# A change to a kernel

A Trainium2 kernel in Tile. Each change is traced through the code before it is run; then its result is given, and at the end why.

## The inputs

From the reference program:

~~~python
D_MODEL = 1024
BATCH = 1
SEQ = 1024
DEPTH = 2
N_MIXERS = 2
RMS_EPS = 1e-6
ROPE_THETA = 10000.0
Q_BLOCK = 128
MAX_POS_OFFSET = 4096
DA_HEADS = 8
DA_QK_DIM = 64
DA_V_DIM = 2 * DA_QK_DIM
DA_WIDTH = DA_HEADS * DA_V_DIM
MLA_HEADS = 8
MLA_Q_LORA = 384
MLA_KV_LORA = 256
MLA_NOPE = 128
MLA_ROPE = 64
MLA_V = 128
MLA_WIDTH = MLA_HEADS * MLA_V
MLA_IN = MLA_Q_LORA + MLA_KV_LORA + MLA_ROPE + MLA_WIDTH
DEPTH_2 = 1
HEAD_DIM = 64
A_GROUPS = 4
A_WIDTH = A_GROUPS * HEAD_DIM
CHUNK = 128
B_HEADS = 6
B_WIDTH = B_HEADS * HEAD_DIM
DIL_PAIRS = ((128, 1), (512, 4), (2048, 16))
C_HEADS_PER_GROUP = 2
C_GROUPS = len(DIL_PAIRS)
C_HEADS = C_GROUPS * C_HEADS_PER_GROUP
C_WIDTH = C_HEADS * HEAD_DIM
C_DILATIONS = tuple(d for (w, d) in DIL_PAIRS for _ in range(C_HEADS_PER_GROUP))
N_OFFSETS = DIL_PAIRS[0][0] // DIL_PAIRS[0][1] + 1
MIX_WIDTH = A_WIDTH + B_WIDTH + C_WIDTH
IN_WIDTH = 2 * A_WIDTH + 3 * B_WIDTH + 3 * C_WIDTH
D_FF = 2816
CONV_WIDTH = 3
EPS = 1e-6
def setup_inputs(seed=0):
    out = dict(first_inputs(seed))
    for name, value in second_inputs(seed + 1).items():
        if name != "x":
            out[name + "_2"] = value
    return out
def setup_inputs(seed=0):
    import zlib
    import numpy as np
    out = dict(_drawn_inputs(seed))
    spreads = {}
    factors = {'norm_g0': 5.215,
     'lam_q1': 125.824,
     'lam_k1': 64.0,
     'lam_q2': 8.0,
     'lam_k2': 8.0,
     'subln_g': 5.964,
     'ada_b1': 4.129,
     'norm_g1': 8.0,
     'q_a_norm_g': 8.0,
     'kv_a_norm_g': 8.0,
     'g_sgu_2': 5.542,
     'conv_b_2': 4.265,
     'b_sp_2': 2.851}
    for name, (base, spread) in spreads.items():
        noise = np.random.default_rng([zlib.crc32(name.encode()), seed]).standard_normal(out[name].shape)
        drawn = base * np.exp(spread * noise) if base else spread * noise
        out[name] = __import__('jax').numpy.asarray(drawn.astype(out[name].dtype))
    for name, factor in factors.items():
        out[name] = (out[name] * factor).astype(out[name].dtype)
    return out
~~~

## The kernel

This version passes the check below. Parts that the changes do not touch are left out, as marked.

~~~python
import math
from contextlib import ExitStack
from itertools import chain
import concourse.bass as bass
import concourse.tile as tile
from concourse import mybir
from concourse.masks import make_identity
F32 = mybir.dt.float32
F32R = mybir.dt.float32r
I32 = mybir.dt.int32
AF = mybir.ActivationFunctionType
ALU = mybir.AluOpType
AX = mybir.AxisListType.X
PSUM = bass.MemoryType.PSUM
DRAM = bass.MemoryType.DRAM
S = 1024
D = 1024
EPS = 1e-6
BIG = 1e30
ZMAX = 41.0
HP_A = HP_M = HP_C = HP_B = 0
LEAD = 0
ROPE_INV = [10000.0 ** (-i / 32.0) for i in range(32)]
SBUF_TAGS = {
# ... lines 25 to 38 left out
}
def alternate(a, b):
    for _ in a:
        next(b, None)
        yield
    yield from b
def drain(g):
    for _ in g:
        pass
def ahead(tc, gen, offset):
    if not offset:
        yield from gen
        return
    while True:
        with tc.high_priority(offset):
            x = next(gen, drain)
        if x is drain:
            return
        yield x
def some(g, n):
    for _ in range(n):
        if next(g, drain) is drain:
            return
        yield
def merge(main, fill):
    for _ in range(LEAD):
        next(fill, None)
    for _ in main:
        next(fill, None)
    drain(fill)
def pace(main, total, early, fill, n):
    w = done = 0
    for x in main:
        w += x or 1
        if next(early, 0) == 0:
            while done < n * w / total:
                next(fill, None)
                done += 1
    drain(early)
    drain(fill)
class Net:
    def __init__(self, ctx, tc, a, stop=None):
        self.tc, self.nc, self.a, self.stop = tc, tc.nc, a, stop
        self.pools = {
            t: ctx.enter_context(tc.tile_pool(name=f"p_{t}", bufs=n)) for t, (_, n) in SBUF_TAGS.items()
        }
        self.cst = ctx.enter_context(tc.tile_pool(name="cst", bufs=1))
        self.sm = ctx.enter_context(tc.tile_pool(name="sm", bufs=4))
        self.ps_s = ctx.enter_context(tc.tile_pool(name="ps_s", bufs=2, space=PSUM))
        self.ps_m = ctx.enter_context(tc.tile_pool(name="ps_m", bufs=2, space=PSUM))
        self.dr = ctx.enter_context(tc.tile_pool(name="dr", bufs=1, space=DRAM))
        self.n = 0
        self.mod = {}
    def t(self, tag, shape, dt=F32):
        self.n += 1
        return self.pools[tag].tile(shape, dt, tag=tag, name=f"{tag}_{self.n}")
    def pm(self, shape=(128, 512), tag="m"):
        self.n += 1
        return self.ps_m.tile(list(shape), F32, tag=tag, name=f"{tag}_{self.n}")
    def pS(self, shape=(128, 1024)):
        self.n += 1
        return self.ps_s.tile(list(shape), F32, tag="s", name=f"s_{self.n}")
    def c(self, shape, name, dt=F32):
        return self.cst.tile(shape, dt, tag=name, name=name)
    def small(self, cols, tag):
        self.n += 1
        bufs = {"nm": 3, "sum": 4, "lse": 2, "ld": 1, "al": 2, "ss": 1}[tag]
        return self.sm.tile([128, cols], F32, tag=tag, name=f"{tag}_{self.n}", bufs=bufs)
    def scratch(self, shape, name):
        return self.dr.tile(shape, F32, tag=name, name=name)
    def lo(self, lo, src, hi, eng=None):
        (eng or self.nc.vector).tensor_sub(lo, src, hi.bitcast(F32))
    def wblock(self, src, k, m, lo_eng=None):
        return self.wload([src], k, m, lo_eng)
    def wload(self, srcs, k, m, lo_eng=None):
# ... lines 114 to 127 left out
        return [(hi[:, i], lo[:, i]) for i in range(k)]
    def mm3(self, out, ws, rs, start=True, stop=True):
        n, last = 0, 3 * len(ws) - 1
        for (wh, wl), (rh, rl) in zip(ws, rs):
            for l, r in ((wh, rh), (wh, rl), (wl, rh)):
                self.nc.tensor.matmul(out, l, r, start=start and n == 0, stop=stop and n == last)
                n += 1
# ... lines 135 to 169 left out
        ps = self.pm((128, 128))
        nc.tensor.transpose(ps[:, 0:off], rows[0:off], self.ident[0:off, 0:off])
        cols = self.c([128, width], tile_name)
# ... lines 173 to 175 left out
    def mask_tile(self, name, op, pattern, mult):
        nc = self.nc
        m = self.t("t2", [128, 128])
        nc.gpsimd.memset(m, 0.0)
        nc.gpsimd.affine_select(m, m, pattern, op, -BIG, base=0, channel_multiplier=mult)
        out = self.c([128, 128], name, F32R)
        nc.scalar.copy(out, m)
        return out
    def rope_tables(self, nme):
# ... lines 185 to 212 left out
        self.tc.keep_in_program_order(nc.scalar.preload_act_table_set("natural_log_exp_and_others"))
    def sigmoid(self, sg, z, src):
        nc = self.nc
        nc.scalar.activation(sg, src, AF.Abs)
        nc.scalar.activation(sg, sg, AF.Exp, scale=-1.0)
        nc.scalar.activation(sg, sg, AF.Ln, bias=1.0)
        nc.vector.scalar_tensor_tensor(sg, z, 0.0, sg, ALU.min, ALU.subtract)
        nc.scalar.activation(sg, sg, AF.Exp)
    def silu_small(self, src, n, name):
        nc = self.nc
        out = self.c([128, n], name)
        t = self.small(n, "ss")
        self.sigmoid(t, src, src)
        nc.vector.tensor_mul(out, src, t)
        return out
# ... lines 228 to 261 left out
    def scale_col(self, g, scale, name):
        out = self.c([128, g.shape[1]], name)
        self.nc.vector.scalar_tensor_tensor(out, scale, 1.0, g, ALU.add, ALU.mult)
        return out
    def stat_acc(self, acc, x, gcol=None, first=False, eng=None):
        nc = self.nc
        if first:
            nc.scalar.activation(acc, x, AF.Square, scale=1.0 if gcol is None else gcol)
            return
        sq = self.t("tf", [128, 512])
        nc.scalar.activation(sq, x, AF.Square, scale=1.0 if gcol is None else gcol)
        (eng or nc.gpsimd).tensor_add(acc, acc, sq)
    def stat_sum(self, acc):
        nc = self.nc
        hi = self.t("t2", [128, 512], F32R)
        nc.scalar.copy(hi, acc)
        lo = self.t("tf", [128, 512], F32R)
        self.lo(lo, acc, hi)
        ps = self.pm()
        nc.tensor.matmul(ps, self.ones_r, hi, start=True, stop=False)
        nc.tensor.matmul(ps, self.ones_r, lo, start=False, stop=True)
        return ps
    def rsqrt_mean(self, out, sums, dim):
        nc = self.nc
        nc.scalar.activation(out, sums, AF.Ln, scale=1.0 / dim, bias=self.eps)
        nc.scalar.activation(out, out, AF.Exp, scale=-0.5)
        return out
    def stat_end(self, acc, dim):
        return self.rsqrt_mean(acc, self.stat_sum(acc), dim)
    def new_xt(self, tags):
        n = 8 // len(tags)
        tiles = [self.t(tag, [128, n, 512]) for tag in tags]
        return tiles, [t[:, i] for t in tiles for i in range(n)]
    def move_xt(self, xs, half, tiles, store):
        n = 8 // len(tiles)
        for g, t in enumerate(tiles):
            ap = xs[g * n * 128:(g + 1) * n * 128, half * 512:(half + 1) * 512].rearrange("(c p) t -> p c t", p=128)
            if store:
                self.nc.sync.dma_start(ap, t)
            else:
                self.nc.sync.dma_start(t, ap)
# ... lines 303 to 322 left out
    def load_x(self):
        nc, a = self.nc, self.a
        toks = []
        for i in range(8):
            tk = self.t(("kk", "qq")[i // 4], [128, 1024])
            nc.sync.dma_start(tk, a["x"][0, i * 128:(i + 1) * 128, :])
            toks.append(tk)
        return toks
    def turn_x(self, toks):
# ... lines 332 to 335 left out
        for half in range(2):
# ... lines 337 to 354 left out
        return res
    def proj(self, ws, hts, half, rows=128):
        ps = self.pm(tag="f")
        self.mm3(ps[0:rows], ws, hts[half])
        return ps
# ... lines 360 to 376 left out
    def qk_rope(self, w, qcol, kcol, hts, perm=1):
        nc = self.nc
        ws = []
# ... lines 380 to 397 left out
        for half in range(2):
# ... lines 399 to 407 left out
            for s in range(2):
                if perm == 1:
                    qt[s].append(self.t("qq", [128, 2, 512], F32R))
                for d in range(2):
                    for i in range(2):
# ... lines 413 to 418 left out
                        else:
                            pp = lambda x: x.rearrange("p (r i) -> p r i", r=perm)
                            hs = slice(half * n, half * n + n)
                            self.move(pp(kk[s][r])[:, :, hs], pp(ksrc))
                            for hl in range(2):
                                self.move(pp(qt[s][hl][r])[:, :, hs], pp(qsrc[:, hl]))
            yield
        if perm == 1:
# ... lines 427 to 430 left out
    def move(self, dst, src):
        self.nc.sync.dma_start(dst.bitcast(F32), src.bitcast(F32))
    def score(self, ps, q, j, kk, ks, stop=True):
        nc = self.nc
        nc.tensor.matmul(ps, q(0, j), kk[:, ks], start=True, stop=False)
        nc.tensor.matmul(ps, q(1, j), kk[:, ks], start=False, stop=stop)
    def v_tiles(self, w, cols, k, rs, perm=1, pair=False):
        nc = self.nc
        ws = self.wblock(w[:, cols:cols + 128], k, 128)
        v = self.t("v", [128, 8, 2, 2, 64] if pair else [128, 2, 8, 128], F32R)
        if perm > 1:
            vt = self.t("z", [128, S])
            n = 512 // perm
            for half in range(2):
                ps = self.proj(ws, rs, half)
                dst = vt.rearrange("p (r i) -> p i r", r=perm)[:, half * n:half * n + n, :]
                nc.scalar.copy(dst, ps.rearrange("p (i r) -> p i r", r=perm))
                yield
        for half in range(2):
            if perm == 1:
                ps = self.proj(ws, rs, half)
                src = self.t("tf", [128, 512])
                nc.scalar.copy(src, ps)
            else:
                src = vt[:, half * 512:half * 512 + 512]
            ps = self.pm((128, 4, 128), "f")
            for i in range(4):
                nc.tensor.transpose(ps[:, i], src[:, i * 128:i * 128 + 128], self.ident)
            ks = slice(4 * half, 4 * half + 4)
            if pair:
                src = ps.rearrange("p k (e d) -> p k e d", e=2)
                hi, lo = v[:, ks, :, 0, :], v[:, ks, :, 1, :]
            else:
                src, hi, lo = ps, v[:, 0, ks], v[:, 1, ks]
            nc.scalar.copy(hi, src)
            self.lo(lo, src, hi)
            if perm == 1:
                yield
        return v
    def silu_block(self, w, cols, hts, box):
        nc = self.nc
        ws = self.wblock(w[:, cols:cols + 128], 8, 128)
        z = self.t("z", [128, S])
        box.append(z)
        for half in range(2):
            zh = z[:, half * 512:half * 512 + 512]
            ps = self.proj(ws, hts, half)
            sg = self.t("tf", [128, 512])
            nc.scalar.copy(zh, ps)
            self.sigmoid(sg, zh, ps)
            nc.gpsimd.tensor_mul(zh, zh, sg)
            yield
    def exp_row(self, ps, scale):
        nc = self.nc
        nm = self.small(1, "nm")
        nc.vector.reduce_max(nm, ps, axis=AX, negate=True)
        nc.vector.tensor_scalar_mul(nm, nm, scale)
        e = self.t("e", [128, S])
        sm = self.small(1, "sum")
        nc.scalar.activation(e, ps, AF.Exp, bias=nm, scale=scale, accum_out=sm)
        nc.vector.reciprocal(sm, sm)
        return e, sm
    def pt_new(self, n=4):
        return [self.t("pt", [128, 4, 512], F32R) for _ in range(n)]
    def pt_fill(self, pts, p, slot, ktiles):
        nc = self.nc
        qs = slice(slot * 128, slot * 128 + 128)
        for g in range((ktiles + 3) // 4):
            n = min(4, ktiles - 4 * g)
            ps = self.pm((128, 4, 128))
            for i in range(n):
                kt = 4 * g + i
                nc.tensor.transpose(ps[:, i], p[:, kt * 128:(kt + 1) * 128], self.ident)
            hi, lo = pts[2 * g][:, 0:n, qs], pts[2 * g + 1][:, 0:n, qs]
            nc.scalar.copy(hi, ps[:, 0:n])
            self.lo(lo, ps[:, 0:n], hi)
    def pv(self, v, pts):
        ps = self.pm()
        self.mm3(ps, [(v[:, 0, k], v[:, 1, k]) for k in range(8)],
                 [(pts[2 * (k // 4)][:, k % 4], pts[2 * (k // 4) + 1][:, k % 4]) for k in range(8)])
        return ps
    def out_proj(self, w, ots, gcol, xs_in, xs_out, half, tags, stats, accs, box):
        nc = self.nc
        tiles, xt = self.new_xt(tags)
        box += [tiles, xt]
        self.move_xt(xs_in, half, tiles, False)
        for n in range(8):
            ws = self.wblock(w[:, n * 128:(n + 1) * 128], 8, 128)
            ps = self.pm(tag="f")
            self.mm3(ps, ws, ots)
            nc.vector.scalar_tensor_tensor(xt[n], ps, gcol[:, n:n + 1], xt[n], ALU.mult, ALU.add)
            for acc, gc in zip(accs, stats):
                self.stat_acc(acc, xt[n], None if gc is None else gc[:, n:n + 1], first=n == 0, eng=nc.vector)
            yield
        if xs_out is not None:
            self.move_xt(xs_out, half, tiles, True)
    def keep_o(self, o):
        t = self.t("h4", [128, 2, 512], F32R)
        self.nc.scalar.copy(t[:, 0], o)
        self.lo(t[:, 1], o, t[:, 0])
        return t[:, 0], t[:, 1]
    def put_o(self, o, od, c, half, ots):
        if ots is None:
            self.nc.sync.dma_start(od[c, :, half * 512:half * 512 + 512], o)
        else:
            ots[half][c] = self.keep_o(o)
    def load_o(self, od, half, cs, ots, fac=None):
        nc = self.nc
        sl = slice(half * 512, half * 512 + 512)
        for c in cs:
            raw = self.t("tf", [128, 512])
            nc.sync.dma_start(raw, od[c, :, sl])
            if fac is not None and c >= 5:
# ... lines 544 to 550 left out
            if c % 2:
                yield
    def last_head(self, att, w0, w1, early, loads, proj, hold=0):
        w = done = 0
        for x in att:
# ... lines 556 to 568 left out
        for _ in proj:
            next(loads[1], None)
        drain(loads[1])
    def da_attention(self, h, kk, q, box, od, ots=None):
        nc = self.nc
        def end(o, half):
            nc.vector.tensor_mul(o, o, box[1][:, half * 512:half * 512 + 512])
            self.put_o(o, od, h, half, ots)
        for half in range(2):
# ... lines 578 to 602 left out
    def lambdas(self):
        nc, a = self.nc, self.a
        lam = []
        for i in (1, 2):
            ta, tb = self.t("t2", [128, 64]), self.t("t2", [128, 64])
            nc.sync.dma_start(ta, a[f"lam_q{i}"].rearrange("(o n) -> o n", o=1).to_broadcast([128, 64]))
            nc.sync.dma_start(tb, a[f"lam_k{i}"].rearrange("(o n) -> o n", o=1).to_broadcast([128, 64]))
            nc.vector.tensor_mul(ta, ta, tb)
            l = self.c([128, 1], f"lam{i}")
            nc.vector.reduce_sum(l, ta, axis=AX)
            nc.scalar.activation(l, l, AF.Exp)
            lam.append(l)
        lam_init = 0.8 - 0.6 * math.exp(0.0)
        self.neglam = self.c([128, 1], "neglam")
        nc.vector.tensor_sub(self.neglam, lam[1], lam[0])
        nc.vector.tensor_scalar_add(self.neglam, self.neglam, -lam_init)
        self.subg = self.c([128, 1], "subg")
        nc.vector.tensor_scalar_mul(self.subg, self.col["subln_g"], 1.0 - lam_init)
    def layer0(self):
# ... lines 622 to 629 left out
        (tiles0, xt0, rr0), (tiles1, xt1, rr1) = self.turn_x(toks)
        drain(mods((1, "scale0"), ()))
        acol = self.scale_col(self.col["norm_g0"], self.mod["scale0"], "acol0")
        space = [self.t("z", [128, 2, 512]), self.t("z", [128, 2, 512]), self.t("v", [128, 4, 512])]
        scaled = [t[:, i] for t in space for i in range(t.shape[1])]
        for c in range(8):
            nc.vector.scalar_tensor_tensor(scaled[c], xt0[c], acol[:, c:c + 1], rr0, ALU.mult, ALU.mult)
        drain(mods((0, "shift0"), (1, 3, 5)))
        shift = self.mod["shift0"]
        hts = [self.make_h(xt0, rr0, acol, shift, scaled), self.make_h(xt1, rr1, acol, shift)]
        xs0 = self.scratch([D, S], "xs0")
        for half, tiles in enumerate((tiles0, tiles1)):
            self.move_xt(xs0, half, tiles, True)
        if self.stop == "h0":
            return self.dump_h(hts)
        od = self.scratch([8, 128, S], "od0")
        w = a["w_in0"]
        def qk(h, box):
            box.append((yield from self.qk_rope(w, h * 128, 1024 + h * 128, hts)))
        def v(h, box):
            box.append((yield from self.v_tiles(w, 2048 + h * 128, 8, hts)))
        def z(h, box):
            yield from self.silu_block(w, 3072 + h * 128, hts, box)
        box = []
        drain(qk(0, box))
        self.lambdas()
        self.columns("cols_b", 56, ["b_ada_2", "final_norm_g"])
        self.columns("cols_c", 62, ["g_mix_2", "g_ffn_2", "g_sgu_2", "conv_b_2"])
        late = chain(
            self.modulation(cs, a["ada_w0"], self.col["ada_b0"], [(2, "gate0")]),
            self.modulation(cs, a["ada_w1"], self.col["ada_b1"], [(1, "scale1"), (0, "shift1"), (2, "gate1")]))
        for h in range(7):
            (kq,), box, b2 = box, [], []
            fill = alternate(chain(v(h, b2), qk(h + 1, box), z(h, b2)), some(late, 4 if h else 8))
            merge(ahead(self.tc, self.da_attention(h, *kq, b2, od), HP_A), fill)
        drain(late)
        (kq,), b2 = box, []
        self.xs1 = self.scratch([D, S], "xs1")
        ots = [[None] * 8, [None] * 8]
        acc = self.t("z", [128, 2, 512])
        xbox = [[], []]
        proj = [
            self.out_proj(a["w_out0"], ots[half], self.mod["gate0"], xs0, self.xs1, half, tags, [None], [acc[:, half]],
                          xbox[half])
            for half, tags in enumerate((("kk", "kk", "ab", "ab"), ("pt", "pt")))]
        self.last_head(
            self.da_attention(7, *kq, b2, od, ots), 4, 4, chain(v(7, b2), z(7, b2)),
            [self.load_o(od, half, range(7), ots[half]) for half in range(2)], proj[0])
        acol = self.scale_col(self.col["norm_g1"], self.mod["scale1"], "acol1")
        res = []
        for half in range(2):
            drain(proj[half])
            res.append(self.make_h(xbox[half][1], self.stat_end(acc[:, half], D), acol, self.mod["shift1"]))
        return res
    def lora_norm(self, w, c0, n, dim, gcol, hts, tags):
        nc = self.nc
        accs = [self.t("t2", [128, 512]) for _ in range(2)]
        raws = []
        for b in range(n):
            ws = self.wblock(w[:, c0 + b * 128:c0 + (b + 1) * 128], 8, 128)
            raw = self.t("e", [128, S])
            for half in range(2):
                ps = self.proj(ws, hts, half)
                r = raw[:, half * 512:half * 512 + 512]
                nc.vector.tensor_copy(r, ps)
                self.stat_acc(accs[half], r, first=b == 0)
            raws.append(raw)
        rrs = [self.stat_end(acc, dim) for acc in accs]
        out = [[], []]
        for b in range(n):
            for half in range(2):
                x = self.t("tf", [128, 512])
                nc.vector.scalar_tensor_tensor(
                    x, raws[b][:, half * 512:half * 512 + 512], gcol[:, b:b + 1], rrs[half], ALU.mult, ALU.mult)
                t = self.t(tags[(2 * b + half) % len(tags)], [128, 2, 512], F32R)
                nc.scalar.copy(t[:, 0], x)
                self.lo(t[:, 1], x, t[:, 0])
                out[half].append((t[:, 0], t[:, 1]))
        return out
    def mla_kpe(self, w, c0, hts, kd):
        nc = self.nc
        ws = self.wload([w[:, c0:c0 + 64]] * 2, 8, 128)
        kpe = self.t("e", [128, S], F32R)
        for half in range(2):
            sl = slice(half * 512, half * 512 + 512)
            ps = self.proj(ws, hts, half)
            t = self.t("tf", [128, 512])
            nc.scalar.copy(t, ps)
# ... lines 718 to 754 left out
    def split_psum(self, ps, dst):
        self.nc.scalar.copy(dst[:, 0], ps)
        self.lo(dst[:, 1], ps, dst[:, 0])
    def mla_head(self, h, wq, wkv, qa, ckv, qpe, box):
        nc = self.nc
        ws = self.wblock(wq[:, h * 192:h * 192 + 128], 3, 128)
        qn = []
        for half in range(2):
            t = self.t("h4", [128, 2, 512], F32R)
            self.split_psum(self.proj(ws, qa, half), t)
            qn.append(t)
            yield
        qp = []
        for hl in range(2):
            t = self.t("h4", [128, S], F32R)
            nc.sync.dma_start(t.bitcast(F32), qpe[h, hl:hl + 1].to_broadcast([2, 64, S]))
            qp.append(t)
        ws = self.wblock(wkv[:, h * 256:h * 256 + 128], 2, 128)
        kn = []
        for half in range(2):
            t = self.t("h4", [128, 2, 512], F32R)
            self.split_psum(self.proj(ws, ckv, half), t)
            kn.append(t)
            yield
        box += [qn, qp, kn]
    def mla_v(self, h, wkv, ckv, box):
        box.append((yield from self.v_tiles(wkv, h * 256 + 128, 2, ckv)))
    def mla_attention(self, h, qn, qp, kn, vbox, kpe, zd, od, ots=None):
        nc = self.nc
        scale = 192.0 ** -0.5
        for half in range(2):
            pts = self.pt_new()
            z = self.t("t2", [128, 512])
            nc.sync.dma_start(z, zd[h, :, half * 512:half * 512 + 512])
            for slot in range(4):
                qi = half * 4 + slot
                ql = slice(slot * 128, slot * 128 + 128)
                qs = slice(qi * 128, qi * 128 + 128)
                ps = self.pS()
                for kh in range(2):
                    ks = slice(kh * 512, kh * 512 + 512)
                    o = ps[:, ks]
                    q, k = qn[half], kn[kh]
                    nc.tensor.matmul(o, q[:, 0, ql], k[:, 0], start=True, stop=False)
                    nc.tensor.matmul(o, q[:, 0, ql], k[:, 1], start=False, stop=False)
                    nc.tensor.matmul(o, q[:, 1, ql], k[:, 0], start=False, stop=False)
                    nc.tensor.matmul(o, qp[0][:, qs], kpe[:, ks], start=False, stop=False)
                    nc.tensor.matmul(o, qp[1][:, qs], kpe[:, ks], start=False, stop=True)
                e, r = self.exp_row(ps, scale)
                nc.gpsimd.tensor_scalar(e, e, r, 1.0, ALU.mult, ALU.mult)
                self.pt_fill(pts, e, slot, 8)
                yield
            ps = self.pv(vbox[0], pts)
            o = self.t("t2", [128, 512])
            nc.vector.tensor_mul(o, ps, z)
            self.put_o(o, od, h, half, ots)
    def layer1(self, hts):
        nc, a = self.nc, self.a
        w = a["w_in1"]
        self.sgn = self.c([128, 1], "sgn")
        for r in range(4):
            nc.vector.memset(self.sgn[32 * r:32 * r + 32], -1.0 if r % 2 == 0 else 1.0)
        zd = self.scratch([8, 128, S], "zd")
        def zp():
            for h in range(8):
                box = []
                yield from self.silu_block(w, 704 + h * 128, hts, box)
                nc.sync.dma_start(zd[h], box[0])
        zg = zp()
        kd = self.scratch([128, S], "kd")
        qa = self.lora_norm(w, 0, 3, 384, self.col["q_a_norm_g"], hts, ("kk", "kk", "ab"))
        ckv = self.lora_norm(w, 384, 2, 256, self.col["kv_a_norm_g"], hts, ("qq",))
        qpe = self.scratch([8, 2, 64, S], "qpe")
        for g in (self.mla_kpe(w, 640, hts, kd), self.mla_qpe(a["w_q_b"], qa, qpe)):
            for _ in g:
                next(zg)
                next(zg)
        drain(zg)
        kpe = self.t("h4", [128, S], F32R)
        nc.sync.dma_start(kpe.bitcast(F32), kd)
        od = self.scratch([8, 128, S], "od1")
        cs2 = self.silu_small(self.col["c_2"], 8, "c2_act")
        mods = self.modulation(
            cs2, a["w_ada_2"][0], self.col["b_ada_2"],
            [(1, "scale_m"), (0, "shift_m"), (2, "gate_m"), (4, "scale_f"), (3, "shift_f"), (5, "gate_f")],
            "z", "tb", 1024)
        def head(h, box):
            return self.mla_head(h, a["w_q_b"], a["w_kv_b"], qa, ckv, qpe, box)
        box = []
        drain(head(0, box))
        for h in range(7):
            cur, box, vbox = box, [], []
            fill = alternate(chain(self.mla_v(h, a["w_kv_b"], ckv, vbox), head(h + 1, box)), some(mods, 4))
            merge(ahead(self.tc, self.mla_attention(h, *cur, vbox, kpe, zd, od), HP_M), fill)
        drain(mods)
        m2 = self.mod
        for nme in ("gate_m", "gate_f"):
# ... lines 852 to 860 left out
        xbox = [[], []]
        proj = [
            self.out_proj(a["w_out1"], ots[half], m2["gate1"], self.xs1, None, half, tags, [None, fg],
                          [accs[half][:, 0], accs[half][:, 1]], xbox[half])
            for half, tags in enumerate((("kk",) * 4, ("pt", "pt")))]
        self.last_head(
            self.mla_attention(7, *cur, vbox, kpe, zd, od, ots), 4, 4, self.mla_v(7, a["w_kv_b"], ckv, vbox),
            [self.load_o(od, half, range(7), ots[half]) for half in range(2)], proj[0], 3)
        hts = []
        for half in range(2):
            drain(proj[half])
            tiles, xt = xbox[half]
            acc, accg = accs[half][:, 0], accs[half][:, 1]
            sums, sums_g = self.stat_sum(acc), self.stat_sum(accg)
            rr = self.rsqrt_mean(acc, sums, D)
            rr2 = self.t("tf", [128, 512])
            nc.vector.tensor_mul(rr2, rr, rr)
            nc.vector.tensor_mul(accg, sums_g, rr2)
            rf = self.rsqrt_mean(accg, accg, D)
            nc.vector.tensor_mul(rf, rf, rr)
            hts.append(self.make_h(xt, rf, acol_f, m2["shift_m"]))
            for c in range(8):
                nc.vector.scalar_tensor_tensor(xt[c], xt[c], fg[:, c:c + 1], rr, ALU.mult, ALU.mult)
# ... lines 884 to 886 left out
        return hts
    def plain_block(self, w, c0, hts):
        ws = self.wblock(w[:, c0:c0 + 128], 8, 128)
        for half in range(2):
            yield self.proj(ws, hts, half)
    def gelu(self, ps, dst):
        nc = self.nc
        c1 = 2.0 * math.sqrt(2.0 / math.pi)
        nc.scalar.copy(dst, ps)
        t = self.t("tf", [128, 512])
        nc.scalar.activation(t, ps, AF.Square)
        nc.vector.tensor_scalar(t, t, 0.044715 * c1, c1, ALU.mult, ALU.add)
        nc.vector.tensor_mul(t, t, dst)
        sg = self.t("tf", [128, 512])
        self.sigmoid(sg, t, t)
        nc.gpsimd.tensor_mul(dst, dst, sg)
    def mixer_a(self, w, hts, od):
        nc, a = self.nc, self.a
        wsp = self.t("e", [128, 4, 128])
        nc.sync.dma_start(wsp, a["w_sp_2"][0].rearrange("g t s -> t g s"))
        nc.gpsimd.affine_select(wsp, wsp, [[0, 4], [-1, 128]], ALU.is_ge, 0.0, base=0, channel_multiplier=1)
        ps = self.pm((128, 4, 128))
        for g in range(4):
            nc.tensor.transpose(ps[:, g], wsp[:, g], self.ident)
        wt = self.t("e", [128, 2, 512], F32R)
        self.split_psum(ps.rearrange("p g t -> p (g t)"), wt)
        bsp = self.t("t2", [128, 2, 128])
        for g in range(4):
            nc.sync.dma_start(
                bsp[64 * (g % 2):64 * (g % 2) + 64, g // 2], a["b_sp_2"][0, g:g + 1].to_broadcast([64, 128]))
        for b in range(2):
            v = self.t("kk", [128, 2, 8, 64])
            vt = self.t("z", [128, S])
            for half, ps in enumerate(self.plain_block(w, 256 + b * 128, hts)):
                self.gelu(ps, vt[:, half * 512:half * 512 + 512])
                yield
            for half in range(2):
                ps = self.pm((128, 4, 128))
                for i in range(4):
                    nc.tensor.transpose(ps[:, i], vt[:, (4 * half + i) * 128:(4 * half + i + 1) * 128], self.ident)
                nc.scalar.copy(v[:, :, 4 * half:4 * half + 4].rearrange("p e n c -> p n e c"),
                               ps.rearrange("p n (e c) -> p n e c", e=2))
            v3 = v.rearrange("p g n c -> p (g n) c")
            sq = self.t("ab", [128, 16, 64])
            nc.scalar.activation(sq, v3, AF.Square)
            rr = self.t("t2", [128, 16])
            nc.vector.reduce_sum(rr, sq, axis=AX)
            nc.scalar.activation(rr, rr, AF.Ln, scale=1.0 / 64, bias=self.eps)
            nc.scalar.activation(rr, rr, AF.Exp, scale=-0.5)
            nc.vector.tensor_mul(v3, v3, rr.rearrange("p (a o) -> p a o", o=1).to_broadcast([128, 16, 64]))
            vf = v.rearrange("p g n c -> p g (n c)")
            vh, vl = self.t("kk", [128, 2, 512], F32R), self.t("ab", [128, 2, 512], F32R)
            nc.scalar.copy(vh, vf)
            self.lo(vl, vf, vh)
            m = self.t("ab", [128, 8, 2, 64])
            for g in range(2):
                gs = slice((2 * b + g) * 128, (2 * b + g + 1) * 128)
                ps = self.pm(tag="f")
                self.mm3(ps, [(wt[:, 0, gs], wt[:, 1, gs])], [(vh[:, g], vl[:, g])])
                nc.vector.tensor_copy(m[:, :, g], ps.rearrange("p (n c) -> p n c", n=8))
            u = self.t("z", [128, S])
            for half, ps in enumerate(self.plain_block(w, b * 128, hts)):
                self.gelu(ps, u[:, half * 512:half * 512 + 512])
                yield
            for half in range(2):
                ps = self.pm((128, 4, 128))
                for i in range(4):
                    nc.tensor.transpose(ps[:, i], m[:, 4 * half + i].rearrange("p g c -> p (g c)"), self.ident)
                y = self.t("tf", [128, 4, 128])
                nc.vector.scalar_tensor_tensor(
                    y, ps, self.col["g_sgu_2"][:, b:b + 1], bsp[:, b:b + 1].to_broadcast([128, 4, 128]),
                    ALU.mult, ALU.add)
                y = y.rearrange("p n t -> p (n t)")
                nc.vector.tensor_mul(y, y, u[:, half * 512:half * 512 + 512])
                nc.sync.dma_start(od[b, :, half * 512:half * 512 + 512], y)
    def mixer_b_qk(self, w, p, hts, box):
        nc = self.nc
        wq, wk = (self.wblock(w[:, c0 + p * 128:c0 + p * 128 + 128], 8, 128) for c0 in (512, 896))
        kk = [self.t("kk", [128, S], F32R) for _ in range(2)]
        qt = [[], []]
        for half in range(2):
            ab = []
            for ws, scale in ((wq, 0.125), (wk, 1.0)):
                ps = self.proj(ws, hts, half)
                t = self.t("ab", [128, 2, 512], F32R)
                nc.scalar.activation(t[:, 0], ps, AF.Copy, scale=scale)
                nc.vector.scalar_tensor_tensor(t[:, 1], ps, scale, t[:, 0].bitcast(F32), ALU.mult, ALU.subtract)
                ab.append(t)
                yield
            for e in range(2):
                es = slice(64 * e, 64 * e + 64)
                qt[e].append(self.t("qq", [128, 2, 512], F32R))
                for d in range(2):
                    r = slice(64 * d, 64 * d + 64)
                    self.move(kk[e][r, half * 512:half * 512 + 512], ab[1][es, d])
                    self.move(qt[e][half][r], ab[0][es])
        qf = [lambda hl, j, e=e: qt[e][j // 4][:, hl, (j % 4) * 128:(j % 4) * 128 + 128] for e in range(2)]
        box += [kk, qf]
    def mixer_v(self, w, cols, hts, perm, box):
        box.append((yield from self.v_tiles(w, cols, 8, hts, perm=perm, pair=True)))
    def fold(self, ps, y, e):
        nc = self.nc
        a0, b0 = 64 * e, 64 * (1 - e)
        t = self.t("t2", [128, 512])
        nc.scalar.copy(t[a0:a0 + 64], ps[b0:b0 + 64])
        yv = y[a0:a0 + 64]
        tv, pv = t[a0:a0 + 64], ps[a0:a0 + 64]
        if len(yv.shape) == 3:
            tv, pv = (x.rearrange("p (r i) -> p r i", r=yv.shape[1]) for x in (tv, pv))
        nc.vector.tensor_add(yv, pv, tv)
    def mixer_b_attention(self, p, kk, q, vbox, od, ots=None):
        nc = self.nc
        for half in range(2):
            y = self.t("t2", [128, 512])
            for e in range(2):
                pts = self.pt_new(2 + 2 * half)
                for slot in range(4):
                    qi = 4 * half + slot
                    wd = (qi + 1) * 128
                    qs = slice(qi * 128, wd)
                    ps = self.pS()
                    for k0 in range(0, wd, 512):
                        ks = slice(k0, min(wd, k0 + 512))
                        last = wd <= k0 + 512
                        self.score(ps[:, ks], q[e], qi, kk[e], ks, stop=not last)
                        if last:
                            nc.tensor.matmul(ps[:, qs], self.ident_r, self.off_b, start=False, stop=True)
                    zs = ps[:, 0:wd]
                    u = self.t("e", [128, S])[:, 0:wd]
                    nc.vector.tensor_scalar_min(u, zs, ZMAX)
                    nc.scalar.activation(u, u, AF.Exp)
                    stay = self.t("tb", [128, S])[:, 0:wd]
                    nc.scalar.activation(stay, u, AF.Ln, bias=1.0)
                    nc.vector.tensor_tensor_scan(
                        stay[:, ::-1], self.ones1.to_broadcast([128, wd]), stay[:, ::-1], 0.0, ALU.mult, ALU.add)
                    nc.scalar.activation(stay, stay, AF.Exp, scale=-1.0)
                    nc.gpsimd.tensor_mul(u, u, stay)
                    self.pt_fill(pts, u, slot, qi + 1)
                    yield qi + 1
                o = self.pm()
                v = vbox[0]
                nk = 4 * half + 4
                for kt in range(nk):
                    q0 = max(0, kt - 4 * half) * 128
                    for hl in range(2):
                        nc.tensor.matmul(
                            o[:, q0:512], v[:, kt, e].rearrange("p l d -> p (l d)"),
                            pts[2 * (kt // 4) + hl][:, kt % 4, q0:512],
                            start=kt == 0 and hl == 0, stop=kt == nk - 1 and hl == 1)
                self.fold(o, y, e)
            self.put_o(y, od, 2 + p, half, ots)
    def mixer_c_qk(self, w, g, d, hts, box):
        box += yield from self.qk_rope(w, 1664 + g * 128, 2048 + g * 128, hts, perm=d)
    def mixer_c_attention(self, g, d, kk, q, vbox, lse, od):
# ... lines 1041 to 1044 left out
        for e in range(2):
            stat = self.small(16, "lse")
            for half in range(2):
# ... lines 1048 to 1082 left out
                for a_ in range(np_):
# ... lines 1084 to 1090 left out
                    self.lo(pt[:, 1, sl], tp[:, sl], pt[:, 0, sl])
                    pts.append(pt)
                v = vbox[0]
                for i, j in enumerate(js):
                    todo = [(a_, hl) for a_ in range(np_) if i in parts[a_] for hl in range(2)]
                    for n, (a_, hl) in enumerate(todo):
                        kt = j - (np_ - 1 - a_)
                        nc.tensor.matmul(o[:, i * 128:i * 128 + 128], v[:, kt, e].rearrange("p l d -> p (l d)"),
# ... lines 1099 to 1132 left out
        nc.vector.tensor_sub(lg, lg, bc(mx))
        nc.scalar.activation(lg, lg, AF.Exp)
        sm = self.small(16, "al")
        nc.vector.reduce_sum(sm, lv, axis=AX)
        nc.vector.reciprocal(sm, sm)
        nc.vector.tensor_mul(lg, lg, bc(sm))
        nc.vector.tensor_mul(l[:, 0], l[:, 0], l[:, 1])
        nc.sync.dma_start(fac.rearrange("h (p j) -> p h j", j=8), l[:, 0])
    def mixers(self, hts):
        nc, a = self.nc, self.a
        w = a["w_in_2"][0]
        od = self.scratch([8, 128, S], "od2")
        self.od2 = od
        lse, fac = self.scratch([2, 6, S], "lse"), self.scratch([6, S], "fac")
        dil = (1, 4, 16)
        def qk(i, box):
            return self.mixer_c_qk(w, i, dil[i], hts, box) if i < 3 else self.mixer_b_qk(w, i - 3, hts, box)
        vcol = lambda i: 2432 + i * 128 if i < 3 else 1280 + (i - 3) * 128
        self.off_b = self.mask_tile("off_b", ALU.is_gt, [[-1, 128]], 1)
        ma = self.mixer_a(w, hts, od)
        box = []
        drain(qk(0, box))
        for i in range(5):
            cur, box, vbox = box, [], []
            vgen = self.mixer_v(w, vcol(i), hts, dil[i] if i < 3 else 1, vbox)
            nxt = qk(i + 1, box)
            if i < 3:
                att = self.mixer_c_attention(i, dil[i], *cur, vbox, lse, od)
                drain(vgen)
                if i == 0:
                    drain(ma)
                merge(ahead(self.tc, att, HP_C), nxt)
            else:
                att = self.mixer_b_attention(i - 3, *cur, vbox, od)
                pace(ahead(self.tc, att, HP_B), 72, vgen, nxt, 4)
            if i == 2:
                self.alphas_c(lse, fac)
        self.columns("cols_a", 88, ["conv_w0", "conv_w1"])
        self.columns("cols_b", 56, ["conv_w2"])
        m2 = self.mod
        acol = self.scale_col(self.col["g_ffn_2"], m2["scale_f"], "acol3")
        self.xs3 = self.scratch([D, S], "xs3") if self.stop else None
        ots = [[None] * 8, [None] * 8]
        acc = self.t("z", [128, 2, 512])
        xbox = [[], []]
        proj = [
            self.out_proj(a["w_out_2"][0], ots[half], m2["gate_m"], self.xs2, self.xs3, half, tags, [None],
                          [acc[:, half]], xbox[half])
            for half, tags in enumerate((("kk", "kk", "ab", "ab"), ("pt", "pt")))]
        cs = (0, 1, 2, 3, 5, 6, 7)
        cur, vbox = box, []
        self.last_head(
            self.mixer_b_attention(2, *cur, vbox, od, ots), 20, 52, self.mixer_v(w, vcol(5), hts, 1, vbox),
            [self.load_o(od, half, cs, ots[half], fac) for half in range(2)], proj[0])
        hts = []
        for half in range(2):
            drain(proj[half])
            hts.append(self.make_h(xbox[half][1], self.stat_end(acc[:, half], D), acol, m2["shift_f"]))
        return hts, [x[1] for x in xbox]
    def conv(self, ps, j):
        nc = self.nc
        col = lambda i: self.col[f"conv_w{i}"][:, j:j + 1]
        t = self.t("e", [128, S])
        nc.scalar.activation(t, ps, AF.Identity, scale=col(2), bias=self.col["conv_b_2"][:, j:j + 1])
        for i, sh in ((1, 1), (0, 2)):
            nc.vector.scalar_tensor_tensor(t[:, sh:], ps[:, 0:S - sh], col(i), t[:, sh:], ALU.mult, ALU.add)
        return t
    def ffn(self, hts, xts):
        nc, a = self.nc, self.a
        w = a["w_up_2"][0]
        nb = 22
        acts = []
        def up(b):
            ts = []
            for j in (b, nb + b):
                ws = self.wblock(w[:, j * 128:(j + 1) * 128], 8, 128)
                ps = self.pS()
                for half in range(2):
                    self.mm3(ps[:, half * 512:half * 512 + 512], ws, hts[half])
                ts.append(self.conv(ps, j))
            g, v = ts
            nc.scalar.activation(g, g, AF.Silu)
            nc.gpsimd.tensor_mul(g, g, v)
            tag = ("kk", "qq", "pt", "qq", "pt")[b % 5]
            if tag == "pt":
                pair = self.t(tag, [128, 2, S], F32R)
                hi, lo = pair[:, 0], pair[:, 1]
            else:
                hi, lo = self.t(tag, [128, S], F32R), self.t(tag, [128, S], F32R)
            nc.scalar.copy(hi, g)
            self.lo(lo, g, hi)
            acts.append((hi, lo))
        sizes = [4, 4, 3, 3, 3]
        b, g0 = 0, 0
        for k in sizes:
            while b < g0 + 5:
                up(b)
                b += 1
            self.down(g0, k, acts, xts, (0, 1))
            g0 += k
        while b < nb:
            up(b)
            b += 1
        for half in range(2):
# ... lines 1237 to 1239 left out
    def down(self, g0, k, acts, xts, halves):
# ... lines 1241 to 1244 left out
        for n2 in range(4):
            ws = self.wblock(wd[r0:r0 + k * 128, n2 * 256:(n2 + 1) * 256], k, 256)
            for n in (2 * n2, 2 * n2 + 1):
                wn = [tuple(x[:, (n % 2) * 128:(n % 2) * 128 + 128] for x in p) for p in ws]
                for half in halves:
                    sl = slice(half * 512, half * 512 + 512)
                    ps = self.pm(tag="f")
                    self.mm3(ps, wn, [(h[:, sl], l[:, sl]) for h, l in acts[g0:g0 + k]])
                    xc = xts[half][n]
                    nc.vector.scalar_tensor_tensor(xc, ps, gate[:, n:n + 1], xc, ALU.mult, ALU.add)
# ... lines 1255 to 1277 left out
    def dump_h(self, hts):
        nc = self.nc
        for half in range(2):
            for c in range(8):
                t = self.t("t2", [128, 512])
                nc.vector.tensor_add(t, hts[half][c][0].bitcast(F32), hts[half][c][1].bitcast(F32))
                nc.sync.dma_start(self.a["out"][0, c * 128:(c + 1) * 128, half * 512:half * 512 + 512], t)
    def dump_x(self, xs):
        self.nc.sync.dma_start(self.a["out"][0], xs)
# ... lines 1287 to 1289 left out
        hts = self.layer0()
# ... lines 1291 to 1296 left out
        hts = self.layer1(hts)
# ... lines 1298 to 1301 left out
        hts, xts = self.mixers(hts)
# ... lines 1303 to 1309 left out
def body(tc, a, stop=None):
    with ExitStack() as ctx:
        Net(ctx, tc, a, stop).run()
_INS = [
# ... lines 1314 to 1318 left out
def kernel(**inputs):
# ... lines 1320 to 1325 left out
    given["inv4"] = np.tile(np.array(ROPE_INV, np.float32), 4).reshape(128, 1)
    for n, v in given.items():
        arrays[f"in_{n}_dram"] = v
        aps[n] = nc.dram_tensor(f"in_{n}_dram", v.shape, mybir.dt.from_np(v.dtype), kind="ExternalInput").ap()
    aps["out"] = nc.dram_tensor("out_0_dram", (1, S, D), F32, kind="ExternalOutput").ap()
# ... lines 1331 to 1335 left out
~~~

## The check

Each version is built for the chip and then run in the instruction-level simulator with its race detector on. The run must end, and the outputs must be finite and agree with the reference within bounds. A version can fail by a data race, a semaphore race, a deadlock, NaN or inf, wrong values, a read of memory that it has not written, or a refusal by the build. The simulator fills memory that was never written with NaN and refuses most reads of bytes that still belong to an earlier tile. Tile gives a tile its slot at its first write; tiles of one tag take their slots in the order in which the code first writes them, while other ready work may be reordered; a deadlock over slots is found when the kernel is built. The race detector takes semaphore waits and drains, with what follows from them, as order. Queue order serves between TensorE's matmuls and transposes, except in the row-tile case below; on another engine it does not order a compute instruction's write after an earlier compute instruction's read, whatever the distance. It also counts as data races, when nothing orders them, two engines on one PSUM bank and 32-partition quadrant, reads included; two matmuls from different row tiles of one tiling mode into one bank and quadrant; and two Pool instructions in which different Q7 cores both read or both write the same 16 partitions, the cores being counted from each operand's start partition. A wait on an engine's compute instruction covers its earlier compute instructions. Most reads of SBUF or PSUM bytes last written under another tensor's name are refused, padding included.

## Change 1, to the kernel above

~~~diff
--- before.py
+++ after.py
@@ -467,19 +467,20 @@
             if perm == 1:
                 yield
         return v
-    def silu_block(self, w, cols, hts, box):
-        nc = self.nc
-        ws = self.wblock(w[:, cols:cols + 128], 8, 128)
-        z = self.t("z", [128, S])
-        box.append(z)
-        for half in range(2):
-            zh = z[:, half * 512:half * 512 + 512]
-            ps = self.proj(ws, hts, half)
-            sg = self.t("tf", [128, 512])
-            nc.scalar.copy(zh, ps)
-            self.sigmoid(sg, zh, ps)
-            nc.gpsimd.tensor_mul(zh, zh, sg)
-            yield
+    def silu_blocks(self, w, cols, hts, box):
+        nc = self.nc
+        wss = [self.wblock(w[:, c:c + 128], 8, 128) for c in cols]
+        zs = [self.t("z", [128, S]) for _ in cols]
+        box += zs
+        for half in range(2):
+            for ws, z in zip(wss, zs):
+                zh = z[:, half * 512:half * 512 + 512]
+                ps = self.proj(ws, hts, half)
+                sg = self.t("tf", [128, 512])
+                nc.scalar.copy(zh, ps)
+                self.sigmoid(sg, zh, ps)
+                nc.gpsimd.tensor_mul(zh, zh, sg)
+                yield
     def exp_row(self, ps, scale):
         nc = self.nc
         nm = self.small(1, "nm")
@@ -649,7 +650,7 @@
         def v(h, box):
             box.append((yield from self.v_tiles(w, 2048 + h * 128, 8, hts)))
         def z(h, box):
-            yield from self.silu_block(w, 3072 + h * 128, hts, box)
+            yield from self.silu_blocks(w, [3072 + h * 128], hts, box)
         box = []
         drain(qk(0, box))
         self.lambdas()
@@ -816,11 +817,14 @@
             nc.vector.memset(self.sgn[32 * r:32 * r + 32], -1.0 if r % 2 == 0 else 1.0)
         zd = self.scratch([8, 128, S], "zd")
         def zp():
-            for h in range(8):
+            for hs in ((0, 1), (2,), (3,), (4,), (5,), (6,), (7,)):
                 box = []
-                yield from self.silu_block(w, 704 + h * 128, hts, box)
-                nc.sync.dma_start(zd[h], box[0])
+                yield from self.silu_blocks(w, [704 + h * 128 for h in hs], hts, box)
+                for h, z in zip(hs, box):
+                    nc.sync.dma_start(zd[h], z)
         zg = zp()
+        for _ in range(4):
+            next(zg)
         kd = self.scratch([128, S], "kd")
         qa = self.lora_norm(w, 0, 3, 384, self.col["q_a_norm_g"], hts, ("kk", "kk", "ab"))
         ckv = self.lora_norm(w, 384, 2, 256, self.col["kv_a_norm_g"], hts, ("qq",))
@@ -915,17 +919,20 @@
             nc.sync.dma_start(
                 bsp[64 * (g % 2):64 * (g % 2) + 64, g // 2], a["b_sp_2"][0, g:g + 1].to_broadcast([64, 128]))
         for b in range(2):
+            blocks = [(self.wblock(w[:, c0:c0 + 128], 8, 128), self.t("z", [128, S])) for c0 in (256 + b * 128, b * 128)]
+            for half in range(2):
+                for ws, z in blocks:
+                    self.gelu(self.proj(ws, hts, half), z[:, half * 512:half * 512 + 512])
+                yield
+            vt, u = blocks[0][1], blocks[1][1]
             v = self.t("kk", [128, 2, 8, 64])
-            vt = self.t("z", [128, S])
-            for half, ps in enumerate(self.plain_block(w, 256 + b * 128, hts)):
-                self.gelu(ps, vt[:, half * 512:half * 512 + 512])
-                yield
             for half in range(2):
                 ps = self.pm((128, 4, 128))
                 for i in range(4):
                     nc.tensor.transpose(ps[:, i], vt[:, (4 * half + i) * 128:(4 * half + i + 1) * 128], self.ident)
                 nc.scalar.copy(v[:, :, 4 * half:4 * half + 4].rearrange("p e n c -> p n e c"),
                                ps.rearrange("p n (e c) -> p n e c", e=2))
+            yield
             v3 = v.rearrange("p g n c -> p (g n) c")
             sq = self.t("ab", [128, 16, 64])
             nc.scalar.activation(sq, v3, AF.Square)
@@ -938,16 +945,14 @@
             vh, vl = self.t("kk", [128, 2, 512], F32R), self.t("ab", [128, 2, 512], F32R)
             nc.scalar.copy(vh, vf)
             self.lo(vl, vf, vh)
+            yield
             m = self.t("ab", [128, 8, 2, 64])
             for g in range(2):
                 gs = slice((2 * b + g) * 128, (2 * b + g + 1) * 128)
                 ps = self.pm(tag="f")
                 self.mm3(ps, [(wt[:, 0, gs], wt[:, 1, gs])], [(vh[:, g], vl[:, g])])
                 nc.vector.tensor_copy(m[:, :, g], ps.rearrange("p (n c) -> p n c", n=8))
-            u = self.t("z", [128, S])
-            for half, ps in enumerate(self.plain_block(w, b * 128, hts)):
-                self.gelu(ps, u[:, half * 512:half * 512 + 512])
-                yield
+            yield
             for half in range(2):
                 ps = self.pm((128, 4, 128))
                 for i in range(4):
@@ -959,6 +964,7 @@
                 y = y.rearrange("p n t -> p (n t)")
                 nc.vector.tensor_mul(y, y, u[:, half * 512:half * 512 + 512])
                 nc.sync.dma_start(od[b, :, half * 512:half * 512 + 512], y)
+            yield
     def mixer_b_qk(self, w, p, hts, box):
         nc = self.nc
         wq, wk = (self.wblock(w[:, c0 + p * 128:c0 + p * 128 + 128], 8, 128) for c0 in (512, 896))
@@ -1151,17 +1157,17 @@
         self.off_b = self.mask_tile("off_b", ALU.is_gt, [[-1, 128]], 1)
         ma = self.mixer_a(w, hts, od)
         box = []
-        drain(qk(0, box))
+        next(ma)
+        next(ma)
+        drain(alternate(qk(0, box), some(ma, 4)))
         for i in range(5):
             cur, box, vbox = box, [], []
             vgen = self.mixer_v(w, vcol(i), hts, dil[i] if i < 3 else 1, vbox)
             nxt = qk(i + 1, box)
             if i < 3:
                 att = self.mixer_c_attention(i, dil[i], *cur, vbox, lse, od)
-                drain(vgen)
-                if i == 0:
-                    drain(ma)
-                merge(ahead(self.tc, att, HP_C), nxt)
+                drain(chain(vgen, some(ma, 2)))
+                merge(ahead(self.tc, att, HP_C), chain(ma, nxt) if i == 0 else nxt)
             else:
                 att = self.mixer_b_attention(i - 3, *cur, vbox, od)
                 pace(ahead(self.tc, att, HP_B), 72, vgen, nxt, 4)
@@ -1203,14 +1209,19 @@
         nb = 22
         acts = []
         def up(b):
-            ts = []
-            for j in (b, nb + b):
-                ws = self.wblock(w[:, j * 128:(j + 1) * 128], 8, 128)
-                ps = self.pS()
+            js = (b, nb + b)
+            wss, pss = [], []
+            for j in js:
+                wss.append(self.wblock(w[:, j * 128:(j + 1) * 128], 8, 128))
+                pss.append(self.pS())
+                if b:
+                    for half in range(2):
+                        self.mm3(pss[-1][:, half * 512:half * 512 + 512], wss[-1], hts[half])
+            if b == 0:
                 for half in range(2):
-                    self.mm3(ps[:, half * 512:half * 512 + 512], ws, hts[half])
-                ts.append(self.conv(ps, j))
-            g, v = ts
+                    for ps, ws in zip(pss, wss):
+                        self.mm3(ps[:, half * 512:half * 512 + 512], ws, hts[half])
+            g, v = [self.conv(ps, j) for ps, j in zip(pss, js)]
             nc.scalar.activation(g, g, AF.Silu)
             nc.gpsimd.tensor_mul(g, g, v)
             tag = ("kk", "qq", "pt", "qq", "pt")[b % 5]
~~~

### Trace

**Step 1. Hunks, in order.**
- `silu_block` becomes `silu_blocks`: weight blocks for all columns first, one `z` tile per column, yields per (half, column). Tags: weights, `z`, `tf`, PSUM `f`.
- The layer0 `z` generator passes a one-column list.
- `zp` pairs heads 0 and 1, stores after the pair, and takes four steps before `lora_norm`. Touches `zd`.
- `mixer_a`: both GELU blocks come first, two `z` tiles are live, and there are new yields.
- `mixers`: `ma` is spread over `qk(0)`, `vgen` and attention 0. Shared tags: weights, `z`, `tf`, `kk`, `ab`, `e`, `t2`, PSUM `m` and `f`.
- `up`: both `pS` tiles are filled before either `conv`; block 0 alternates halves.

**Step 2. `silu_blocks` with one column (layer0).** `box += zs` extends the caller's list in place. `b2` gets v first, because `chain(v(h, b2), qk(h + 1, box), z(h, b2))` runs v to its end, and then z. So `box[1]` is still z. The operations per half are those of the old body.

**Step 3. The pair in layer1.** Are there two `z` slots? The bufs table is left out, but layer0 writes `space = [self.t("z", ...), self.t("z", ...), ...]` in full before `make_h` reads `scaled`, so two are live at once in the passing code. Order of first writes: z0 at trip (half 0, head 0), z1 at (half 0, head 1), then half 1 of each. Four yields. The fifth `next` issues `zd[0]` and `zd[1]` stores, then head 2 allocates its z. Its first write waits for the store of z0, which depends only on earlier work. Each DMA reads a tile with both halves written. Two weight blocks are live, as `wq, wk` already are in `mixer_b_qk`. This part closes.

**Step 4. Does `next(zg)` run dry?** The total of yields is 4 for the pair plus 6 times 2, so 16, the same as 8 times 2 before. Four are taken early, leaving 12. The loop `for _ in g: next(zg); next(zg)` takes two per yield of `mla_kpe` and `mla_qpe`. A thirteenth call would raise StopIteration. Their yields are in left-out lines. One per half in `mla_kpe` and one per 128-column block of the 512 rope columns in `mla_qpe` would give 6, hence exactly 12, and the sixteenth yield is still legal. The final `drain(zg)` then issues the last store. More than 6 yields would stop the build, but no printed line shows that.

**Step 5. `ma` step count.** Per b: two GELU yields, one after the v transposes, one after `self.lo(vl, vf, vh)`, one after m, one after the y stores: 6, so 12 in all. `next(ma)` twice takes 1 and 2. `some(ma, 4)` takes 3 to 6; `alternate` ends with `yield from b`, so all four run whatever the yields of `qk(0)`. At i=0 `some(ma, 2)` takes 7 and 8. `chain(ma, nxt)` takes 9 to 12, then the end. At i=1 and 2, `next(g, drain) is drain` returns at once. `merge` drains its fill, so both `od[0]` and `od[1]` are stored before `load_o` is traced.

**Step 6. `z` and weights in `mixer_a`.** Steps 1 and 2 use both weight blocks fully with nothing between; steps 7 and 8 likewise, after `vgen` ended. `vt` is read in step 3, `u` in step 6. At b=1 the two new tiles need the b=0 pair, released by step 6. `v_tiles` at i=0 has perm 1 and takes no `z`; at i=1 `ma` is already over. Two slots suffice.

**Step 7. `kk`.** Four slots are evident: `("kk",) * 4` for one `out_proj`. Current keys take two; v and vh two. At b=1, v follows the released b=0 v. `qk(1)` writes its keys after `ma` ends, into slots freed by `v3`/`vf` reads and by `self.mm3(ps, ..., [(vh[:, g], vl[:, g])])`. No step of `ma` needs attention 0 to finish. This holds.

**Step 8. `ab`, the tight one.** vl lives from step 4 to step 5 and m from step 5 to step 6. Could `qk(0)` want two `ab` tiles between? The printed yield of `qk_rope` stands at the end of each half. With those two yields the order is: half 0, step 3, half 1, step 4, tail, steps 5 and 6. vl then comes after half 1's last first-write, and nothing of qk stands behind it. If an unseen yield splits a half, qk tiles would be written between vl and m. With only two `ab` slots, a qk tile waiting for vl while two `f` banks are full could stop. The slot count, the tag use in `rope_half` and the extra yields are left out, so this remains possible but unshown.

**Step 9. `e`, `t2` and PSUM `m` across attention 0.** wt stays in an `e` slot from step 1 to step 11, bsp in `t2` to step 12. `lora_norm` keeps three `e` raws alive together, so at least two slots remain; it also keeps two `t2` accumulators plus `hi`. Steps 9 and 12 now take PSUM `m` between attention yields; each bank is evacuated immediately into `v` or a `tf` y, then released. An attention output open in one bank leaves the other for them. The inner lines of `mixer_c_attention` are partly left out; the visible ones give no cycle.

**Step 10. `up`.** `ps_s` has bufs=2 and each tile spans two banks. At b=0 the matmul groups are A half 0, B half 0, A half 1, B half 1: four different banks, so one group's start flag cannot clear another group's bits, as the PSUM page of the Trainium skill describes the zero region. At b≥1, tile A is complete, then B, then both convs. The next `pS` waits for a conv that follows only from earlier matmuls. `g, v` keep their order: js is (b, nb + b), the zip keeps it, and `conv(ps, j)` picks matching taps. Two `e` tiles are live as before. Silu goes to g alone.

**Step 11. Values and operands.** `gelu(self.proj(...), z half)` reads the same PSUM shape; column 256 + b·128 feeds `vt`, b·128 feeds `u`, as before. `gpsimd.tensor_mul` touches only SBUF. No new engine or operand type appears; bank and slot reuse is by Tile's tracked accesses.

**Step 12. Weighing.** No certain fault is found. The riskiest new access is the interleaved `ab` use of vl and m with `qk(0)`; with the printed end-of-half yield alone, vl would come after qk's second half, which closes it only as far as shown. The remaining doubts are the unseen yield counts (step 4) and slots (step 8), where the failure would be a build stop or deadlock. The forecast is a pass.

Verdict before the run: it passes the check (chance of passing: 69 in 100).

### Result

The version passed the check.

## Why change 1 passed

A near version deadlocked:

~~~text
DeadlockException: Deadlock detected!
Tile wr_2868_14704 (needed by I-14705, InstDMACopy from kernel.py::386) is waiting for a slot of tag 'wr' of pool 'p_wr' (bufs=2); all of that tag's slots are held by wr_2797_14214, wr_2798_14218.
Tile wh_2795_14212 (needed by I-14216, InstTensorCopy from kernel.py::126) is waiting for a slot of tag 'wh' of pool 'p_wh' (bufs=2); all of that tag's slots are held by wh_2782_14156, wh_2790_14201.
Tile e_2854_14620 (needed by I-14629, InstTensorCopy from kernel.py::1063) is waiting for a slot of tag 'e' of pool 'p_e' (bufs=3); all of that tag's slots are held by e_2714_13723, e_2829_14477, e_2843_14553.
[cut]
~~~

From that version to this one:

~~~diff
--- before.py
+++ after.py
@@ -1167,5 +1167,5 @@
             if i < 3:
                 att = self.mixer_c_attention(i, dil[i], *cur, vbox, lse, od)
-                drain(alternate(vgen, some(ma, 2)))
+                drain(chain(vgen, some(ma, 2)))
                 merge(ahead(self.tc, att, HP_C), chain(ma, nxt) if i == 0 else nxt)
             else:
~~~

The easiest place to break is `mixer_a` at b=1. It now builds two weight blocks before its first `yield`, and both stay live until its second GELU step.

`drain(chain(vgen, some(ma, 2)))` keeps this right. `chain` runs `v_tiles` through both halves first, so its weights have had their last reader before `mixer_a` asks for two blocks. The two `ma` steps then follow with nothing between.

The near version differs only in `alternate(vgen, some(ma, 2))`. There `v_tiles` does half 0 and yields with half 1 still needing its weights. The message gives tag `wh` bufs=2, held by `wh_2782_14156` and `wh_2790_14201`, with `wh_2795_14212` waiting. Likely these are the `v_tiles` block and `mixer_a`'s first and second blocks.

The holder's release needs the half 1 projection of `v_tiles`. Its `f` tile comes in code order behind `mixer_a`'s projection from the waiting block, so the cycle closes. The `wr` and `e` waits are likely consequences.

The deciding rule, slots granted in the code's order of first writes within a tag, is the checker's as stated; bufs=2 is from the message. The kernel before the change ran `drain(vgen)` before `drain(ma)`, and `plain_block` held one block at a time.

On a chip. No chip run of this version is shown, and a pass in the simulator leaves that open.

The trace in hindsight. The forecast was right. 

Step 6 decided it: "steps 7 and 8 likewise, after `vgen` ended" is the ordering the near version lacks. The step did not say what would follow otherwise, and step 12 ranked the `ab` tiles as riskiest, whereas the printed lines of the near version's message, which is cut, name weight tags and `e`.

Step 4 rested on unseen yields of `mla_kpe` and `mla_qpe`. The pass settles that they make at most 12 `next(zg)` calls. Step 7's two key tiles, step 8's `ab` count and step 9's attention lines rested on left-out code; the pass settles that no slot cycle arises there. Step 9's "at least two slots remain" for `e` agrees with bufs=3 in the message.

To carry over. When a generator is changed to hold two slots of a two-slot tag across a `yield`, check that no generator interleaved with it is suspended while holding a slot of that tag that only its later, queued-behind work can release.
